# A change to a kernel

A Trainium2 kernel in raw Bass for eight cores. Each change is traced through the code before it is run; then its result is given, and at the end why.

## The inputs

From the reference program:

~~~python
D_MODEL = 1024
BATCH = 16
SEQ = 2048
DEPTH = 1
DEC_BATCH = 8
DEC_SEQ = 64
PAST_LEN = 4096
QBLK = 128
SB_HEADS = 8
SB_HEAD_DIM = 128
SB_WIDTH = SB_HEADS * SB_HEAD_DIM
POOL_WINDOWS = (2, 4, 8, 16)
POOL_GROUPS = len(POOL_WINDOWS)
POOL_WIDTH = D_MODEL
POOL_GROUP_DIM = POOL_WIDTH // POOL_GROUPS
POOL_BUF = max(POOL_WINDOWS) - 1
IN_COLS = 4 * SB_WIDTH + 2 * POOL_WIDTH + 2 * D_MODEL
EPS = 1e-6
def setup_inputs(seed: int = 0) -> dict:
    key = jax.random.key(seed)
    ks = jax.random.split(key, 13)
    f = jnp.float32
    nrm = lambda k, s, sc: jax.random.normal(k, s, f) * sc
    return {
        "x_prompt": nrm(ks[0], (BATCH, SEQ, D_MODEL), 1.0),
        "x_sample": nrm(ks[1], (DEC_BATCH, DEC_SEQ, D_MODEL), 1.0),
        "cache_k": nrm(ks[2], (DEPTH, DEC_BATCH, PAST_LEN, SB_HEADS, SB_HEAD_DIM), 1.0),
        "cache_v": nrm(ks[3], (DEPTH, DEC_BATCH, PAST_LEN, SB_HEADS, SB_HEAD_DIM), 1.0),
        "state_pool": nrm(ks[4], (DEPTH, DEC_BATCH, POOL_BUF, POOL_WIDTH), 1.0),
        "norm_g": 1.0 + nrm(ks[5], (DEPTH, D_MODEL), 0.05),
        "w_in": nrm(ks[6], (DEPTH, D_MODEL, IN_COLS), D_MODEL ** -0.5),
        "w_pool": nrm(ks[7], (DEPTH, POOL_GROUPS, POOL_GROUP_DIM, POOL_GROUP_DIM), POOL_GROUP_DIM ** -0.5),
        "pool_scale": 1.0 + nrm(ks[8], (DEPTH, POOL_WIDTH), 0.1),
        "w_br_a": nrm(ks[9], (DEPTH, SB_WIDTH, D_MODEL), SB_WIDTH ** -0.5),
        "w_br_b": nrm(ks[10], (DEPTH, POOL_WIDTH, D_MODEL), POOL_WIDTH ** -0.5),
        "w_out": nrm(ks[11], (DEPTH, D_MODEL, D_MODEL), D_MODEL ** -0.5),
        "final_g": 1.0 + nrm(ks[12], (D_MODEL,), 0.05),
    }
~~~

## The kernel

This version passes the check below. Parts that the changes do not touch are left out, as marked.

~~~python
import contextlib
from dataclasses import dataclass
import numpy as np
import concourse.bass as bass
import concourse.mybir as mybir
from concourse.bass_utils import run_bass_kernel_spmd
F32 = mybir.dt.float32
BF16 = mybir.dt.bfloat16
I32 = mybir.dt.int32
AF = mybir.ActivationFunctionType
ALU = mybir.AluOpType
D = 1024
KC = 8
NH = 8
POOLBUF = 15
SCALE = 128.0 ** -0.5
EPS = 1e-6
MASKV = -240.0
NXS = 11
NXL = 3
NO = 6
GS = 8
HALVES = [{0: [], 1: [0], 2: [1], 3: [2], 4: [3], 5: [4], 6: [5], 7: [6, 7]},
          {0: [0], 1: [1], 2: [2], 3: [3], 4: [4], 5: [5], 6: [], 7: [6, 7]}]
class Eng:
    def __init__(self, e):
        self.e = e
        self.had = {}
    def wait_ge(self, sem, value):
        if value > self.had.get(id(sem), 0):
            self.had[id(sem)] = value
            self.e.wait_ge(sem, value)
# ... lines 33 to 63 left out
def build_nc(NSEQ=2, T=2048, PAST=4096, DS=64):
    nc = bass.Bass("TRN2", target_bir_lowering=False)
    def IN(n, s):
        return nc.dram_tensor(n, s, F32, kind="ExternalInput").ap()
    def OUT(n, s):
        return nc.dram_tensor(n, s, F32, kind="ExternalOutput").ap()
# ... lines 70 to 90 left out
    TT = T // 128
    NPB = PAST // 128
    NCU = NPB // GS
    NQ = T // 512
    TX = T + DS
    LAST = NSEQ - 1
    offs = {"at": 16512}
    def alloc(name, shape, dt):
        nb = 2 if dt == BF16 else 4
        for d in shape[1:]:
            nb *= d
        at = (offs["at"] + 31) // 32 * 32
        offs["at"] = at + nb
        assert offs["at"] <= 229376, name
        return nc.alloc_sbuf_tensor_at(name, shape, dt, offset=at)
    ident_bf = alloc("ident_bf", [128, 128], BF16)
# ... lines 107 to 120 left out
    W = [alloc("W%d" % i, [128, KC, 4, 128], BF16) for i in range(3)]
    hT = alloc("hT", [128, KC, TX], BF16)
    GAT = alloc("GAT", [128, KC, TX], BF16)
    gb_at = (offs["at"] + 31) // 32 * 32
    GBT = alloc("GBT", [128, KC, TX], BF16)
# ... lines 126 to 128 left out
    kT = [alloc("kT0", [128, T], BF16)]
    vtok = [alloc("vtok0", [128, TT, 128], BF16)]
    kvst = [alloc("kvst%d" % i, [128, 2, 2, 128], F32) for i in range(2)]
    ktokb = alloc("ktokb", [128, 8, 128], BF16)
    part_b = offs["at"]
    U = alloc("U", [128, 2, 528], F32)
# ... lines 135 to 140 left out
    E = [alloc("E%d" % i, [128, 1024], F32) for i in range(2)]
# ... lines 142 to 148 left out
    kTc = [alloc("kTc%d" % i, [128, GS, 128], BF16) for i in range(NCU)]
    cst = [alloc("cst%d" % i, [128, GS, 128], BF16) for i in range(NCU)]
    offs["at"] = region
    wout = alloc("wout", [128, KC, D], BF16)
# ... lines 153 to 156 left out
    MT = alloc("MT", [128, KC, TX], BF16)
# ... lines 158 to 169 left out
    psZ = [nc.alloc_psum_tensor("psZ%d" % i, [128, 1024], F32) for i in range(2)]
    psO = nc.alloc_psum_tensor("psO", [128, 512], F32)
    psP = [nc.alloc_psum_tensor("psP%d" % i, [128, 512], F32) for i in range(3)]
    ps = [psZ[0][:, 0:512], psZ[0][:, 512:1024], psZ[1][:, 0:512], psZ[1][:, 512:1024], psO[:, :]] + [t[:, :] for t in psP]
    def pst(b):
        return ps[b].bitcast(BF16)
    def pst3(b):
        return pst(b).rearrange("p (k t) -> p k t", k=KC)
    w_in_v = w_in.rearrange("(kc p) c -> p kc c", p=128)
# ... lines 179 to 189 left out
    count = {}
    def tick(name):
        count[name] = count.get(name, 0) + 1
        return count[name] - 1
    def bank(b, signals=True):
        uses[b] += 1
        fills[b] += 1 if signals else 0
        return Use(b, uses[b] - 1, fills[b], b, uses[b] - 1)
    def z_bank(p, both):
        b = 2 * p
        uses[b] += 1
        fills[b] += 1
        if both:
            uses[b + 1] += 1
            return Use(b, uses[b] - 1, fills[b], b + 1, uses[b + 1] - 1)
        return Use(b, uses[b] - 1, fills[b], b, uses[b] - 1)
    def pj_bank():
        return bank(5 + tick("pj") % 3)
    def all_bank():
        return bank(tick("all") % 8)
    def add(kind, **kw):
        plan.append(Step(kind, **kw))
        return plan[-1]
    slot_units = [[], [], []]
    slot_next = [0, 0, 0]
    def new_unit(slot, src):
        q = slot_units[slot]
        u = Unit(slot, len(q), src, prev=q[-1] if q else None)
        q.append(u)
        return u
    PU, BU, MU = {}, {}, {}
# ... lines 221 to 228 left out
    def load_next(slot):
        if slot_next[slot] < len(slot_units[slot]):
            add("wload", u=slot_units[slot][slot_next[slot]])
            slot_next[slot] += 1
    stat_n = {"n": 0}
    def stat():
        stat_n["n"] += 1
        return (stat_n["n"] - 1) % 16
# ... lines 237 to 241 left out
    x_read = [(0, 0)] * (NXS + NXL)
    def plan_xin(s, tt, mt, w0=0):
        b = tick("xfirst") % NXS if s == 0 else NXS + tick("xlate") % NXL
        x_fill[b] += 1
        xin_q.append(add("xin", s=s, tt=tt, n=b, rows=128 if tt < TT else DS,
                         x=dict(fill=x_fill[b], mt=mt, sq=x_read[b][0], hn=x_read[b][1], w0=w0, pod=count.get("pout", 0))))
    def plan_stats(s, tt):
        xi = xin_q.pop(0)
        norm_q.append(add("nstat", s=s, tt=tt, rows=xi.rows, n=tick("norm"), j=stat(), x=dict(tr=tr_use, b=xi.n, fill=xi.x["fill"])))
        x_read[xi.n] = (0, count["norm"])
    def plan_square(k):
        xi = xin_q.pop(0)
        add("nsq", s=xi.s, tt=xi.tt, rows=xi.rows, n=tick("square"), j=k, x=dict(b=xi.n, fill=xi.x["fill"]))
        x_read[xi.n] = (count["square"], 0)
    def plan_norm(k):
        xi = xin_q.pop(0)
        norm_q.append(add("nmul", s=xi.s, tt=xi.tt, rows=xi.rows, n=tick("norm"), j=16 + k,
                          x=dict(tr=tr_use, b=xi.n, fill=xi.x["fill"], rs=count["factor"])))
        x_read[xi.n] = (0, count["norm"])
    def plan_turn(use=None):
        st = norm_q.pop(0)
        use = use or pj_bank()
        tr_use[st.n] = use
        tr_use["last"] = use
        add("ntr", s=st.s, tt=st.tt, rows=st.rows, n=st.n, use=use)
        add("norm_ev", s=st.s, tt=st.tt, rows=st.rows, use=use)
        hT_use[(st.s, st.tt)] = use
    ready = {}
    kvb_at = {}
    def group(kind, s, h, u, tc, t0, wd, key, last=False, j=0, **kw):
        hold = {}
        def first():
            hold["use"] = pj_bank()
            add(kind, s=s, h=h, u=u, tc=tc, t0=t0, wd=wd, half=0, j=j, use=hold["use"], x=dict(kw))
            if wd < 512:
                second()
        def second():
            add(kind, s=s, h=h, u=u, tc=tc, t0=t0, wd=wd, half=1, j=j, use=hold["use"], x=dict(kw))
            u.last = hold["use"]
            if last:
                load_next(u.slot)
        def evac():
            n = tick("kv") if kind == "skv" else 0
            add(kind + "_ev", s=s, h=h, tc=tc, t0=t0, wd=wd, j=j, n=n, use=hold["use"], x=dict(kw, kvb=kvb_at.get(n - 2, 0)))
            ready[key] = hold["use"]
        if wd < 512:
            return [("pe", 0.3, first), ("ev", 0.25, evac)]
        return [("pe", 0.87, first), ("pe", 0.87, second), ("ev", 0.7, evac)]
    def kv_group(s, h, u, t2, last):
        hold = {}
        def half(k):
            def f():
                if k == 0:
                    hold["use"] = pj_bank()
                add("kv", s=s, h=h, u=u, tt=2 * t2 + k, half=k, use=hold["use"])
                if k == 1:
                    u.last = hold["use"]
                    if last:
                        load_next(u.slot)
            return f
        def evac():
            n = tick("kv")
            add("kv_ev", s=s, h=h, tt=2 * t2, n=n, use=hold["use"], x=dict(kvb=kvb_at.get(n - 2, 0)))
            ready[("v", s, h, t2)] = kvb_at[n] = tick("kvb") + 1
        return [("pe", 0.87, half(0)), ("pe", 0.87, half(1)), ("ev", 0.7, evac)]
    def kt_group(s, h, g):
        hold = {}
        def tr():
            hold["use"] = pj_bank()
            add("kt", s=s, h=h, g=g, use=hold["use"], x=dict(src=ready[("v", s, h, 4 * g + 3)]))
        def evac():
            add("kt_ev", s=s, h=h, g=g, use=hold["use"])
            ready[("k", s, h, g)] = hold["use"]
        return [("pe!", 0.5, tr), ("ev", 0.7, evac)]
    def proj_groups(s, h):
        u = PU[(s, h)]
        out = []
        for tc in range(NQ):
            end = tc == NQ - 1 and s != LAST
            out.append(group("q", s, h, u, tc, 512 * tc, 512, ("q", s, h, tc)))
            out.append(kv_group(s, h, u, 2 * tc, False))
            out.append(kv_group(s, h, u, 2 * tc + 1, False))
            out.append(group("ga", s, h, u, tc, 512 * tc, 512, ("ga", s, h, tc), last=end))
            if tc % 2 == 1:
                out.append(kt_group(s, h, tc // 2))
        if s == LAST:
            out.append(group("q", s, h, u, NQ, T, DS, ("q", s, h, NQ)))
            out.append(group("sk", s, h, u, NQ, T, DS, ("sk", s, h)))
            out.append(group("ga", s, h, u, NQ, T, DS, ("ga", s, h, NQ)))
            out.append(group("skv", s, h, u, NQ, T, DS, ("skv", s, h), last=True))
        return out
    def b_chunks(s, half):
        cs = [(tc, 512 * tc, 512) for tc in range(NQ // 2 * (half % 2), NQ // 2 * (half % 2 + 1))]
        if s == LAST and half % 2 == 1:
            cs.append((NQ, T, DS))
        return cs
# ... lines 338 to 350 left out
                def pool(p=p, j=j, end=end):
                    x = dict(p, u=ready[("u", s, g, p["tc"], j)], lev=count.get("lev", 0), nfix=count.get("fix", 0),
                             zp_before=zp_of.get(p["n"] - 1), k=2 * p["n"] + j)
                    count["lev"] = x["lev"] + g + (1 if p["fix"] else 0)
                    if p["fix"]:
                        count["fix"] = x["nfix"] + 1
                    p["x%d" % j] = x
                    add("pool", s=s, g=g, j=j, x=x)
                    if end and j == 1:
                        load_next(u.slot)
                def pbf(p=p, j=j):
                    add("pbf", s=s, g=g, j=j, x=p["x%d" % j])
# ... lines 363 to 369 left out
                def zp(p=p, d=d, hold=hold):
                    hold["use"] = pj_bank()
                    zp_of[p["n"]] = hold["use"]
                    add("zp", s=s, g=g, j=d, use=hold["use"], x=p)
                def zpe(p=p, d=d, hold=hold):
                    add("zp_ev", s=s, g=g, j=d, use=hold["use"], x=dict(p, gb=gb_use[(s, 2 * g + d, p["tc"])]))
                    ready[("z", s)] = hold["use"]
# ... lines 377 to 386 left out
                def f(tc=tc, t0=t0, wd=wd, d=d):
                    use = pj_bank()
                    add("gb", s=s, u=u, j=d, g=g, t0=t0, wd=wd, use=use)
                    u.last = use
                    gb_use[(s, 2 * g + d, tc)] = use
# ... lines 392 to 394 left out
    def lump(s, h):
        x = dict(src=[ready[("ga", s, h, tc)] for tc in range(NQ + (1 if s == LAST else 0))])
        add("silu", s=s, h=h, wd=T + (DS if s == LAST else 0), x=x)
        silu_done[(s, h)] = tick("silu") + 1
        for half in HALVES[min(s, 1)][h]:
            for f in gate_groups(s, half):
                f()
    def head_pairs(s, h):
        out = []
        def unit(kb, a0, off, first, last):
            n = 512 - a0
            return dict(kb=kb, a0=a0, off=off, n=n, diag=kb >= 4 * c, dn=128, carry=not first, last=last, K=128, qn=n, groups=[kb])
# ... lines 407 to 415 left out
        if s == LAST:
            out.append(dict(kind="s", c=NQ, first=True, last=False, K=DS, n0=0, n1=DS,
                            units=[dict(kb=0, a0=0, off=0, n=DS, diag=True, dn=DS, carry=False, last=False, K=DS, qn=DS, groups=[0])]))
            for cu in range(0, NCU, 2):
                un = []
                for r in range(2):
                    grp = list(range(NPB - 1 - GS * (cu + r), NPB - 1 - GS * (cu + r + 1), -1))
                    un.append(dict(kb=0, a0=0, off=512 * r, n=512, diag=False, dn=0, carry=True, last=cu + r == NCU - 1, K=128,
                                   qn=DS, groups=grp, cu=cu + r))
                out.append(dict(kind="c", c=NQ, first=False, last=cu + 2 >= NCU, K=128, n0=0, n1=1024, units=un))
        for p in out:
            p.update(s=s, h=h)
# ... lines 428 to 433 left out
    def plan_attention(s):
        pairs = []
        for h in range(NH):
            pairs += head_pairs(s, h)
        S = len(pairs)
        p_base = count.get("pair", 0)
        first_of = {}
        for i, p in enumerate(pairs):
            first_of.setdefault(p["h"], i)
        chain = {}
        def a1(i):
            p = pairs[i]
            p["i"] = tick("pair")
            p["z"] = z_bank(p["i"] % 2, p["n1"] > 512)
            if p["first"]:
                chain["n"] = tick("chain")
                chain["u"] = 0
                add("zero", n=chain["n"], s=s, x=dict(hn=count["norm"], kind=p["kind"]))
            p["chain"] = chain["n"]
            for un in p["units"]:
                un["in"] = acc[p["chain"] % 2][chain["u"] % 3]
                un["out"] = acc[p["chain"] % 2][(chain["u"] + 1) % 3]
                chain["u"] += 1
            add("A1", x=p)
        def logw(i):
            p = pairs[i]
            for un in p["units"]:
                un["acc0"] = count.get("acc", 0)
                if not un["last"]:
                    count["acc"] = count.get("acc", 0) + 1
                if len(un["groups"]) > 1:
                    un["pre"] = tick("pre") + 1
            count["logw"] = count.get("logw", 0) + (2 if p["n1"] > 512 else 1)
            p["lw"] = pair_logw[p["i"]] = count["logw"]
            add("B", x=p)
            pair_acc[p["i"]] = count.get("acc", 0)
            if p["last"]:
                chain_end[p["chain"]] = (p["lw"], count.get("acc", 0))
        def av(i):
            p = pairs[i]
            if p["first"]:
                chain["o"] = bank(4, signals=False)
            p["o"] = chain["o"]
            add("C", x=p)
            if p["kind"] == "c" and p["last"]:
                cache_av[p["h"]] = p["i"] + 1
            if p["last"]:
                ready[("gat", s, p["c"])] = p["o"]
        def head_extras(h):
            gr = proj_groups(s, h + 1) if h + 1 < NH else []
            bg = [pool_groups(s, half) for half in HALVES[min(s, 1)][h]]
            flat = []
            for b in bg:
                flat += b
            out = []
            if not gr:
                return flat
            a = b = 0
            while a < len(gr) or b < len(flat):
                if b < len(flat) and b * max(len(gr) - 2, 1) <= a * len(flat):
                    out.append(flat[b])
                    b += 1
                elif a < len(gr):
                    out.append(gr[a])
                    a += 1
                else:
                    out.append(flat[b])
                    b += 1
            return out
        def cache_keys(h):
            for cu in range(NCU):
                add("cload", s=s, h=h, g=cu, j=0, x=dict(av=cache_av.get(h - 1), tr=tr_use["last"]))
        def cache_groups(s, h):
            out = []
            for cu in range(NCU):
                hold = {}
                def tr(cu=cu, hold=hold):
                    hold["use"] = pj_bank()
                    add("ct", s=s, h=h, g=cu, use=hold["use"])
                def evac(cu=cu, hold=hold):
                    add("ct_ev", s=s, h=h, g=cu, use=hold["use"])
                    ready[("kc", s, h, cu)] = hold["use"]
                    add("cload", s=s, h=h, g=cu, j=1, use=hold["use"])
                out.append([("pe", 0.5, tr), ("ev", 0.7, evac)])
            return out
        pe_q, ev_q = [], []
        state = {"spent": 0.0}
        def run_pe(target):
            while pe_q and state["spent"] < target - 0.2:
                eng, cost, f = pe_q.pop(0)
                if eng == "pe!":
                    while ev_q:
                        ev_q.pop(0)[2]()
                if eng != "ev" and eng != "bg":
                    f()
                    state["spent"] += cost
                else:
                    ev_q.append((eng, cost, f))
        def run_ev(budget):
            while pe_q and pe_q[0][0] in ("ev", "bg"):
                ev_q.append(pe_q.pop(0))
            while ev_q and budget > 0:
                eng, cost, f = ev_q.pop(0)
                f()
                budget -= cost
        def flush():
            while pe_q or ev_q:
                run_ev(1e9)
                if pe_q:
                    run_pe(state["spent"] + 0.3)
        def first_pool_weights():
            load_next(2)
            plan[-1].x = dict(hn=count["norm"], use=PU[(s, 0)].last)
            add("scales")
        lump(s, 0)
        window = {max(first_of[h] - 2, 0): h for h in range(NH)}
        start = 0
        total = 0.0
        a1(0)
        a1(1)
        add("E", x=pairs[0])
        add("SP", x=pairs[0])
        for i in range(S):
            h = pairs[i]["h"]
            if h == NH - 1 and i == first_of[h]:
                add("wout", s=s, x=dict(pair=p_base + i, kv=count["kv"]))
            if i in window:
                hw = window[i]
                ex = head_extras(hw)
                if s == LAST:
                    cg = cache_groups(s, hw)
                    for k, it in enumerate(cg):
                        ex.insert(min(len(ex), (6 + 3 * k) if hw < NH - 1 else 5 + 2 * k), it)
                    ex.insert(3 if hw < NH - 1 else 1, [("ev", 0.0, lambda hw=hw: cache_keys(hw))])
                if s == 0 and hw == 0:
                    ex.insert(5, [("bg", 0.0, first_pool_weights)])
                pe_q[:] = [pc for it in ex for pc in it]
                total = sum(pc[1] for pc in pe_q if pc[0] in ("pe", "pe!"))
                state["spent"] = 0.0
                start = i
                nh = (first_of[hw + 1] - 2 if hw + 1 < NH else S - 2) - start
            k = i - start
            if i + 1 < S:
# ... lines 577 to 581 left out
            if i + 1 < S:
                add("SP", x=pairs[i + 1])
            boundary = h + 1 < NH and i + 3 == first_of.get(h + 1, -1)
            if boundary:
                flush()
# ... lines 587 to 681 left out
    def run_pieces(pieces):
        for (eng, cost, f) in pieces:
            f()
    load_next(0)
    add("consts")
    for s in range(NSEQ):
# ... lines 688 to 699 left out
            def chunks_of(n):
                return len(prj) if n >= NQ else 4 * n + n // 2
# ... lines 702 to 723 left out
        else:
            add("seq", s=s, x=dict(out=last_out["u"]))
            for k, it in enumerate(prj):
                run_pieces(it)
                if k in (1, 2):
                    add("out_fin", x=late_outs[k - 1])
# ... lines 730 to 732 left out
        rest = plan_merge(s)
        late_outs = plan_out(s, s + 1 if s + 1 < NSEQ else None, *rest)
    totals = dict(count)
    st = contextlib.ExitStack()
    with st:
        def sem(name):
            return st.enter_context(nc.semaphore(name))
        full = [sem("bank%d_full" % b) for b in range(8)]
        free = [sem("bank%d_free" % b) for b in range(8)]
# ... lines 742 to 745 left out
        s_w = [sem("w%d_in" % i) for i in range(3)]
        s_uz = sem("uhist_zeroed")
        s_x = [sem("x%d_in" % i) for i in range(NXS + NXL)]
        s_square = sem("row_squares")
        s_factor = sem("row_factors")
        s_stat = sem("row_stats")
        s_hn = sem("hn_ready")
        s_spt = sem("spt_in")
        s_kvb = sem("kv_bf16")
        s_kv = [sem("kv%d_out" % i) for i in range(2)]
        s_c = [sem("cache%d_in" % i) for i in range(NCU)]
        s_silu = sem("silu_done")
        s_zero = sem("acc_zeroed")
        s_e = sem("exp_z")
        s_sp = sem("softplus")
        s_acc = sem("acc_added")
        s_tmp = sem("sums_added")
        s_pre = sem("sums_of_two")
        s_logw = sem("logw_ready")
# ... lines 765 to 779 left out
        def weights(w, u, cols):
            if u.slot == 0 and u.n == 0:
                for j in cols:
                    w.wait_ge(s_w0[j], 16)
            else:
                w.wait_ge(s_w[u.slot], 64 * (u.n if u.slot == 0 else u.n + 1))
        def y_stored(w, n):
            for i in range(NO):
                w.wait_ge(s_yo[i], 16 * ((n - i + NO - 1) // NO))
        def tensor(e):
            w = Eng(e)
            for p in plan:
# ... lines 792 to 811 left out
                elif p.kind in ("q", "ga", "sk", "u"):
                    col = {"q": 0, "sk": 1, "ga": 3, "u": p.j}[p.kind]
                    if p.half == 0:
                        t = hT_use[(p.s, min(4 * p.tc + 3, TT))]
                        weights(w, p.u, [col])
                        w.wait_ge(free[t.b], t.k + 1)
                        w.wait_ge(free[u.b], u.k)
                    for kc in range(4 * p.half, 4 * p.half + 4):
                        ins = e.matmul(ps[u.b][:, 0:p.wd], lhsT=W[p.u.slot][:, kc, col, :], rhs=hT[:, kc, p.t0:p.t0 + p.wd],
                                       start=kc == 0, stop=kc == KC - 1)
                    if p.half == 1:
                        ins.then_inc(full[u.b], 1)
                elif p.kind == "kv":
                    if p.half == 0:
                        weights(w, p.u, [1, 2])
                        w.wait_ge(free[u.b], u.k)
                    t = hT_use[(p.s, p.tt)]
                    w.wait_ge(free[t.b], t.k + 1)
                    for kc in range(KC):
                        ins = e.matmul(ps[u.b][:, 256 * p.half:256 * p.half + 256], lhsT=hT[:, kc, p.tt * 128:(p.tt + 1) * 128],
                                       rhs=W[p.u.slot][:, kc, 1:3, :].rearrange("p j c -> p (j c)"),
                                       start=kc == 0 and p.half == 0, stop=kc == KC - 1, skip_group_check=p.half == 1)
                    if p.half == 1:
                        ins.then_inc(full[u.b], 1)
                elif p.kind == "skv":
                    if p.half == 0:
                        w.wait_ge(free[u.b], u.k)
                    for kc in range(4 * p.half, 4 * p.half + 4):
                        ins = e.matmul(ps[u.b][0:DS, 0:256], lhsT=hT[:, kc, T:T + DS],
                                       rhs=W[p.u.slot][:, kc, 1:3, :].rearrange("p j c -> p (j c)"), start=kc == 0, stop=kc == KC - 1)
                    if p.half == 1:
                        ins.then_inc(full[u.b], 1)
                elif p.kind == "kt":
                    w.wait_ge(s_kvb, x["src"])
                    w.wait_ge(free[u.b], u.k)
                    for q in range(8):
                        ins = e.transpose(out=pst3(u.b)[:, q, :], in_=ktokb[:, q, :], identity=ident_bf[:])
                    ins.then_inc(full[u.b], 1)
                elif p.kind == "ct":
                    w.wait_ge(s_c[p.g], 16 * (2 * p.h + 1))
                    w.wait_ge(free[u.b], u.k)
                    for q in range(8):
                        ins = e.transpose(out=pst3(u.b)[:, q, :], in_=cst[p.g][:, q, :], identity=ident_bf[:])
                    ins.then_inc(full[u.b], 1)
                elif p.kind == "gb":
                    weights(w, p.u, [])
                    w.wait_ge(free[u.b], u.k)
                    for kc in range(KC):
                        ins = e.matmul(ps[u.b][:, 0:p.wd], lhsT=W[p.u.slot][:, kc, 2 + p.j, :], rhs=hT[:, kc, p.t0:p.t0 + p.wd],
                                       start=kc == 0, stop=kc == KC - 1)
                    ins.then_inc(full[u.b], 1)
                elif p.kind == "zp":
                    n = x["wd"]
# ... lines 865 to 871 left out
                elif p.kind == "A1":
                    z, K, s, h = x["z"], x["K"], x["s"], x["h"]
                    zt = psZ[z.b // 2]
                    u = ready[("q", s, h, x["c"])]
                    w.wait_ge(free[u.b], u.k + 1)
                    for un in x["units"]:
                        off, a0, qn = un["off"], un["a0"], un["qn"]
                        if off < 512:
                            w.wait_ge(free[z.b], z.k)
                        else:
                            w.wait_ge(free[z.b2], z.k2)
                        if x["kind"] == "p":
                            q = qT[h % 2][:, x["c"] * 512 + a0:(x["c"] + 1) * 512]
                        else:
                            q = qTs[h % 2][:, :]
                        for g, kb in enumerate(un["groups"]):
                            if x["kind"] == "p":
                                u = ready[("k", s, h, kb // 8)]
                                w.wait_ge(free[u.b], u.k + 1)
                                k_ap = kT[h % 2][:, kb * 128:(kb + 1) * 128]
                            elif x["kind"] == "s":
                                u = ready[("sk", s, h)]
                                w.wait_ge(free[u.b], u.k + 1)
                                k_ap = kTs[h % 2][:, :]
                            else:
                                u = ready[("kc", s, h, un["cu"])]
                                w.wait_ge(free[u.b], u.k + 1)
                                k_ap = kTc[un["cu"]][:, kb % 8, :]
                            fst = g == 0 and (off in (0, 512) or (off == 128 and x["n0"] == 128))
                            ins = e.matmul(zt[0:K, off + g * qn:off + (g + 1) * qn], lhsT=k_ap, rhs=q,
                                           start=fst, stop=True, skip_group_check=not fst)
                        if un["diag"]:
                            ins = e.matmul(zt[0:K, off:off + un["dn"]], lhsT=ident_bf[0:K, 0:K], rhs=maskneg[0:K, 0:un["dn"]],
                                           start=False, stop=True, skip_group_check=True)
                    ins.then_inc(full[z.b], 1)
                elif p.kind == "B":
# ... lines 908 to 910 left out
                    for c0 in range(0, x["n1"], 512):
                        w.wait_ge(s_sp, x["lw"] - (1 if c0 + 512 < x["n1"] else 0))
                        a, b = max(c0, x["n0"]), min(c0 + 512, x["n1"])
                        ins = e.matmul(zt[0:K, a:b], lhsT=negtri[0:K, 0:K], rhs=sp[0:K, a:b], start=False, stop=True,
                                       skip_group_check=True)
                        for un in x["units"]:
                            off, n, a0, qn, G = un["off"], un["n"], un["a0"], un["qn"], len(un["groups"])
                            if not c0 <= off < c0 + 512:
                                continue
                            if G > 1:
# ... lines 921 to 942 left out
                elif p.kind == "C":
# ... lines 944 to 947 left out
                    for un in x["units"]:
# ... lines 949 to 953 left out
                        for g, kb in enumerate(un["groups"]):
                            if x["kind"] == "p":
                                w.wait_ge(s_kvb, ready[("v", s, h, kb // 2)])
                                v_ap = vtok[h % 2][:, kb, :]
                            elif x["kind"] == "s":
# ... lines 959 to 961 left out
                            else:
                                w.wait_ge(s_c[un["cu"]], 16 * (2 * h + 2))
                                v_ap = cst[un["cu"]][:, kb % 8, :]
                            ins = e.matmul(ps[o.b][:, a0:a0 + qn], lhsT=v_ap, rhs=ATb[0:K, off + g * qn:off + (g + 1) * qn],
# ... lines 966 to 1088 left out
        def vector(e):
            w = Eng(e)
            ntmp = 0
            for p in plan:
                x, u = p.x, p.use
                if p.kind == "consts":
                    w.wait_ge(s_const, 1)
                    for g in range(4):
                        e.tensor_scalar(out=rc[:, g, :], in0=iotf[:], scalar1=float(2 ** (g + 1)), scalar2=None,
                                        op0=ALU.min).then_inc(s_constd, 1)
                    for g in range(4):
                        w.wait_ge(s_constd, g + 1)
# ... lines 1101 to 1124 left out
                elif p.kind == "norm_ev" and p.s > 0:
                    w.wait_ge(full[u.b], u.f)
                    e.tensor_copy(out=hT[:, :, p.tt * 128:p.tt * 128 + p.rows], in_=pst3(u.b)[:, :, 0:p.rows]).then_inc(free[u.b], 1)
                elif p.kind == "q_ev":
                    dst = qT[p.h % 2][:, p.t0:p.t0 + p.wd] if p.tc < NQ else qTs[p.h % 2][:, :]
                    w.wait_ge(full[u.b], u.f)
                    e.tensor_scalar(out=dst, in0=ps[u.b][:, 0:p.wd], scalar1=SCALE, scalar2=None, op0=ALU.mult).then_inc(free[u.b], 1)
                elif p.kind == "sk_ev":
                    w.wait_ge(full[u.b], u.f)
                    e.tensor_copy(out=kTs[p.h % 2][:, :], in_=ps[u.b][:, 0:DS]).then_inc(free[u.b], 1)
                elif p.kind == "ga_ev":
                    w.wait_ge(full[u.b], u.f)
                    e.tensor_copy(out=GAT[:, p.h, p.t0:p.t0 + p.wd], in_=ps[u.b][:, 0:p.wd]).then_inc(free[u.b], 1)
                elif p.kind == "kv_ev":
                    sl = p.n % 2
                    pv = ps[u.b].rearrange("p (t j c) -> p t j c", t=2, j=2)
                    w.wait_ge(s_kv[sl], 32 * (p.n // 2))
                    w.wait_ge(s_kvb, x["kvb"])
                    w.wait_ge(full[u.b], u.f)
                    e.tensor_copy(out=kvst[sl][:, :, :, :].rearrange("p j t c -> p t j c"), in_=pv).then_inc(free[u.b], 1)
                elif p.kind == "skv_ev":
                    sl = p.n % 2
                    w.wait_ge(s_kv[sl], 32 * (p.n // 2))
                    w.wait_ge(s_kvb, x["kvb"])
                    w.wait_ge(full[u.b], u.f)
                    e.tensor_copy(out=kvst[sl][0:DS, :, 0, :], in_=ps[u.b][0:DS, 0:256].rearrange("p (j c) -> p j c", j=2))
                    e.tensor_copy(out=vtoks[p.h % 2][0:DS, :], in_=ps[u.b][0:DS, 128:256]).then_inc(free[u.b], 1)
                elif p.kind == "kt_ev":
                    w.wait_ge(full[u.b], u.f)
                    e.tensor_copy(out=kT[p.h % 2][:, p.g * 1024:(p.g + 1) * 1024], in_=pst(u.b)).then_inc(free[u.b], 1)
                elif p.kind == "ct_ev":
                    w.wait_ge(full[u.b], u.f)
                    e.tensor_copy(out=kTc[p.g][:, :, :].rearrange("p g c -> p (g c)"), in_=pst(u.b)).then_inc(free[u.b], 1)
                elif p.kind == "u_ev":
                    w.wait_ge(s_pbf, 2 * x["p"]["n"] - 1 + p.j)
                    w.wait_ge(full[u.b], u.f)
                    e.tensor_copy(out=U[:, p.j, 16:16 + p.wd], in_=ps[u.b][:, 0:p.wd]).then_inc(free[u.b], 1)
                elif p.kind == "pbf":
                    g, n, k, j = x["g"], x["wd"], x["k"], p.j
                    f = POOLBUF if x["fix"] else 0
                    w.wait_ge(s_pool, k + 1)
                    if x["zp_before"] is not None:
                        w.wait_ge(full[x["zp_before"].b], x["zp_before"].f)
                    e.scalar_tensor_tensor(out=Pbf[:, j, f:n], in0=Sb[g % 2][:, 16 + f:16 + n], scalar=1.0 / 2 ** (g + 1),
# ... lines 1169 to 1176 left out
                elif p.kind == "B":
                    i, K = x["i"], x["K"]
                    sp = SPb[i % 2]
                    for un in x["units"]:
                        if un["last"] and len(un["groups"]) == 1:
                            continue
                        off, n, a0, qn, G = un["off"], un["n"], un["a0"], un["qn"], len(un["groups"])
                        if x["first"]:
                            w.wait_ge(s_zero, x["chain"] + 1)
                        w.wait_ge(s_sp, x["lw"] - (1 if off < 512 < x["n1"] else 0))
                        if G > 1:
                            I = un["in"]
# ... lines 1189 to 1244 left out
        def gpsimd(e):
            w = Eng(e)
            for p in plan:
                x = p.x
                if p.kind == "wload":
# ... lines 1250 to 1256 left out
                    for j, (src, c0) in enumerate(p.u.src):
                        e.dma_start(out=W[p.u.slot][:, :, j, :], in_=src[:, :, c0:c0 + 128]).then_inc(
                            s_w0[j] if p.u.slot == 0 and p.u.n == 0 else s_w[p.u.slot], 16)
                elif p.kind == "consts":
# ... lines 1261 to 1280 left out
                elif p.kind == "seq":
                    if x["out"] is not None:
                        w.wait_ge(full[x["out"].b], x["out"].f)
                    e.memset(Uhist[:], 0.0).then_inc(s_uz, 1)
# ... lines 1285 to 1292 left out
                        e.memset(a0[:, :].rearrange("p (k t) -> p k t", k=4)[:, 0:4:3, :], 0.0)
                        e.memset(a1[:, 256:384], 0.0)
                        e.memset(a2[:, 128:256], 0.0).then_inc(s_zero, 1)
                    else:
                        e.memset(a0[:, 0:DS], 0.0)
                        e.memset(a1[:, 0:DS], 0.0).then_inc(s_zero, 1)
                elif p.kind == "kv_ev":
                    sl = p.n % 2
                    w.wait_ge(free[p.use.b], p.use.k + 1)
                    e.tensor_copy(out=ktokb[:, p.tt % 8:p.tt % 8 + 2, :], in_=kvst[sl][:, 0, :, :])
                    e.tensor_copy(out=vtok[p.h % 2][:, p.tt:p.tt + 2, :], in_=kvst[sl][:, 1, :, :]).then_inc(s_kvb, 1)
                elif p.kind == "cload" and p.j == 0:
                    w.wait_ge(s_spt, 16)
                    w.wait_ge(full[x["tr"].b], x["tr"].f)
                    if p.h > 0:
                        w.wait_ge(s_av, x["av"])
                    e.dma_start(out=cst[p.g][:], in_=ckv[:, NPB - GS * (p.g + 1):NPB - GS * p.g, p.h, :]).then_inc(s_c[p.g], 16)
                elif p.kind == "cload":
                    w.wait_ge(full[p.use.b], p.use.f)
                    e.dma_start(out=cst[p.g][:], in_=cvv[:, NPB - GS * (p.g + 1):NPB - GS * p.g, p.h, :]).then_inc(s_c[p.g], 16)
                elif p.kind == "wout":
                    w.wait_ge(s_av, x["pair"])
                    for i in range(2):
                        w.wait_ge(s_kv[i], 32 * ((x["kv"] - i + 1) // 2))
                    for half in range(2):
                        e.dma_start(out=wout[:, :, half * 512:(half + 1) * 512],
                                    in_=wov[:, :, half * 512:(half + 1) * 512]).then_inc(s_wout, 16)
                elif p.kind == "pool":
                    g, n, k, j = x["g"], x["wd"], x["k"], p.j
                    L = 16 + n
                    w.wait_ge(free[x["u"].b], x["u"].k + 1)
                    w.wait_ge(s_uz, p.s + 1)
# ... lines 1325 to 1327 left out
                    w.wait_ge(s_pbf, k)
                    src, sh, lo, lev = U[:, j, :], 1, 1, x["lev"]
                    for lv in range(g + 1):
                        ins = e.tensor_tensor(out=Sb[lv % 2][:, lo:L], in0=src[:, lo:L], in1=src[:, lo - sh:L - sh], op=ALU.add)
                        src, sh, lo = Sb[lv % 2], 2 * sh, 2 * lo + 1
                        if lv < g or x["fix"]:
                            ins.then_inc(s_lev, 1)
# ... lines 1335 to 1338 left out
                    if x["fix"]:
                        w.wait_ge(s_constd, 8)
                        e.tensor_tensor(out=tfix[:, 0:POOLBUF], in0=src[:, 16:16 + POOLBUF], in1=rc[:, g, 0:POOLBUF],
                                        op=ALU.mult).then_inc(s_fix, 1)
                        w.wait_ge(s_fix, x["nfix"] + 1)
                        if x["zp_before"] is not None:
                            w.wait_ge(full[x["zp_before"].b], x["zp_before"].f)
                        e.tensor_tensor(out=Pbf[:, j, 0:POOLBUF], in0=tfix[:, 0:POOLBUF], in1=U[:, j, 16:16 + POOLBUF],
# ... lines 1347 to 1352 left out
        def sync(e):
            w = Eng(e)
            for p in plan:
# ... lines 1356 to 1364 left out
                elif p.kind == "xin":
# ... lines 1366 to 1368 left out
                    w.wait_ge(s_hn, x["hn"])
                    w.wait_ge(s_w0[1], x["w0"])
                    src = xs[:, :] if p.tt == TT else xp[p.s, p.tt * 128:(p.tt + 1) * 128, :]
                    e.dma_start(out=xt[p.n][0:p.rows, :], in_=src).then_inc(s_x[p.n], 16)
                elif p.kind == "kv_ev":
                    sl = p.n % 2
                    w.wait_ge(free[p.use.b], p.use.k + 1)
                    e.dma_start(out=kview[p.s][:, p.tt:p.tt + 2, p.h, :], in_=kvst[sl][:, 0, :, :]).then_inc(s_kv[sl], 16)
                    e.dma_start(out=vview[p.s][:, p.tt:p.tt + 2, p.h, :], in_=kvst[sl][:, 1, :, :]).then_inc(s_kv[sl], 16)
                elif p.kind == "skv_ev":
                    sl = p.n % 2
                    w.wait_ge(free[p.use.b], p.use.k + 1)
                    e.dma_start(out=k_s[:, p.h * 128:(p.h + 1) * 128], in_=kvst[sl][0:DS, 0, 0, :]).then_inc(s_kv[sl], 16)
                    e.dma_start(out=v_s[:, p.h * 128:(p.h + 1) * 128], in_=kvst[sl][0:DS, 1, 0, :]).then_inc(s_kv[sl], 16)
                elif p.kind == "fgload":
                    w.wait_ge(s_mt, p.n)
                    e.dma_start(out=fg_bc[:], in_=final_g.partition_broadcast(128)).then_inc(s_fg, 16)
                elif p.kind == "xload":
                    n = x["n"]
                    w.wait_ge(s_mt, x["mt"])
                    w.wait_ge(s_yo[n % NO], 16 * (n // NO))
                    e.dma_start(out=ob[n % NO][0:x["rows"], :], in_=x["src"]).then_inc(s_xo[n % NO], 16)
                elif p.kind == "out_fin":
                    n = x["n"]
# ... lines 1393 to 1397 left out
            for i in range(2):
                e.wait_ge(s_kv[i], 32 * ((totals["kv"] - i + 1) // 2))
            for i in range(NO):
                e.wait_ge(s_yo[i], 16 * ((totals["otile"] - i + NO - 1) // NO))
# ... lines 1402 to 1408 left out
_NC_CACHE = {}
def kernel(x_prompt, x_sample, cache_k, cache_v, state_pool, norm_g, w_in, w_pool, pool_scale, w_br_a, w_br_b, w_out, final_g):
# ... lines 1411 to 1414 left out
    DB, DS, _ = x_sample.shape
    PAST = cache_k.shape[2]
    NSEQ = B // n
# ... lines 1418 to 1433 left out
    R = res.results
# ... lines 1435 to 1446 left out
~~~

## The check

Each version is built for the chip and then run in the instruction-level simulator with its race detector on. The run must end, and the outputs must be finite and agree with the reference within bounds. A version can fail by a data race, a semaphore race, a deadlock, NaN or inf, wrong values, a read of memory that it has not written, or a refusal by the build. The simulator fills memory that was never written with NaN and refuses most reads of bytes that still belong to an earlier tile.

## Change 1, to the kernel above

~~~diff
--- before.py
+++ after.py
@@ -267,6 +267,8 @@
         add("norm_ev", s=st.s, tt=st.tt, rows=st.rows, use=use)
         hT_use[(st.s, st.tt)] = use
     ready = {}
+    kt_done = {"n": 0}
+    last_z = {}
     kvb_at = {}
     def group(kind, s, h, u, tc, t0, wd, key, last=False, j=0, **kw):
         hold = {}
@@ -301,18 +303,14 @@
             return f
         def evac():
             n = tick("kv")
-            add("kv_ev", s=s, h=h, tt=2 * t2, n=n, use=hold["use"], x=dict(kvb=kvb_at.get(n - 2, 0)))
+            add("kv_ev", s=s, h=h, tt=2 * t2, n=n, use=hold["use"], x=dict(kvb=kvb_at.get(n - 2, 0), kt=kt_done["n"]))
             ready[("v", s, h, t2)] = kvb_at[n] = tick("kvb") + 1
         return [("pe", 0.87, half(0)), ("pe", 0.87, half(1)), ("ev", 0.7, evac)]
     def kt_group(s, h, g):
-        hold = {}
         def tr():
-            hold["use"] = pj_bank()
-            add("kt", s=s, h=h, g=g, use=hold["use"], x=dict(src=ready[("v", s, h, 4 * g + 3)]))
-        def evac():
-            add("kt_ev", s=s, h=h, g=g, use=hold["use"])
-            ready[("k", s, h, g)] = hold["use"]
-        return [("pe!", 0.5, tr), ("ev", 0.7, evac)]
+            add("kt", s=s, h=h, g=g, n=tick("turned"), x=dict(src=ready[("v", s, h, 4 * g + 3)], z=last_z.get((s, h - 2))))
+            ready[("k", s, h, g)] = kt_done["n"] = count["turned"]
+        return [("bg", 0.0, tr)]
     def proj_groups(s, h):
         u = PU[(s, h)]
         out = []
@@ -445,6 +443,7 @@
             p = pairs[i]
             p["i"] = tick("pair")
             p["z"] = z_bank(p["i"] % 2, p["n1"] > 512)
+            last_z[(s, p["h"])] = p["z"]
             if p["first"]:
                 chain["n"] = tick("chain")
                 chain["u"] = 0
@@ -506,15 +505,11 @@
         def cache_groups(s, h):
             out = []
             for cu in range(NCU):
-                hold = {}
-                def tr(cu=cu, hold=hold):
-                    hold["use"] = pj_bank()
-                    add("ct", s=s, h=h, g=cu, use=hold["use"])
-                def evac(cu=cu, hold=hold):
-                    add("ct_ev", s=s, h=h, g=cu, use=hold["use"])
-                    ready[("kc", s, h, cu)] = hold["use"]
-                    add("cload", s=s, h=h, g=cu, j=1, use=hold["use"])
-                out.append([("pe", 0.5, tr), ("ev", 0.7, evac)])
+                def tr(cu=cu):
+                    add("ct", s=s, h=h, g=cu, n=tick("turned"), x=dict(z=last_z.get((s, h - 1))))
+                    ready[("kc", s, h, cu)] = count["turned"]
+                    add("cload", s=s, h=h, g=cu, j=1, n=count["turned"])
+                out.append([("bg", 0.0, tr)])
             return out
         pe_q, ev_q = [], []
         state = {"spent": 0.0}
@@ -556,14 +551,14 @@
         for i in range(S):
             h = pairs[i]["h"]
             if h == NH - 1 and i == first_of[h]:
-                add("wout", s=s, x=dict(pair=p_base + i, kv=count["kv"]))
+                add("wout", s=s, x=dict(pair=p_base + i, kv=count["kv"], kvb=count["kvb"]))
             if i in window:
                 hw = window[i]
                 ex = head_extras(hw)
                 if s == LAST:
                     cg = cache_groups(s, hw)
                     for k, it in enumerate(cg):
-                        ex.insert(min(len(ex), (6 + 3 * k) if hw < NH - 1 else 5 + 2 * k), it)
+                        ex.insert(min(len(ex), (9 + 3 * k) if hw < NH - 1 else 6 + 2 * k), it)
                     ex.insert(3 if hw < NH - 1 else 1, [("ev", 0.0, lambda hw=hw: cache_keys(hw))])
                 if s == 0 and hw == 0:
                     ex.insert(5, [("bg", 0.0, first_pool_weights)])
@@ -752,6 +747,7 @@
         s_hn = sem("hn_ready")
         s_spt = sem("spt_in")
         s_kvb = sem("kv_bf16")
+        s_turn = sem("keys_turned")
         s_kv = [sem("kv%d_out" % i) for i in range(2)]
         s_c = [sem("cache%d_in" % i) for i in range(NCU)]
         s_silu = sem("silu_done")
@@ -841,18 +837,6 @@
                                        rhs=W[p.u.slot][:, kc, 1:3, :].rearrange("p j c -> p (j c)"), start=kc == 0, stop=kc == KC - 1)
                     if p.half == 1:
                         ins.then_inc(full[u.b], 1)
-                elif p.kind == "kt":
-                    w.wait_ge(s_kvb, x["src"])
-                    w.wait_ge(free[u.b], u.k)
-                    for q in range(8):
-                        ins = e.transpose(out=pst3(u.b)[:, q, :], in_=ktokb[:, q, :], identity=ident_bf[:])
-                    ins.then_inc(full[u.b], 1)
-                elif p.kind == "ct":
-                    w.wait_ge(s_c[p.g], 16 * (2 * p.h + 1))
-                    w.wait_ge(free[u.b], u.k)
-                    for q in range(8):
-                        ins = e.transpose(out=pst3(u.b)[:, q, :], in_=cst[p.g][:, q, :], identity=ident_bf[:])
-                    ins.then_inc(full[u.b], 1)
                 elif p.kind == "gb":
                     weights(w, p.u, [])
                     w.wait_ge(free[u.b], u.k)
@@ -886,16 +870,14 @@
                             q = qTs[h % 2][:, :]
                         for g, kb in enumerate(un["groups"]):
                             if x["kind"] == "p":
-                                u = ready[("k", s, h, kb // 8)]
-                                w.wait_ge(free[u.b], u.k + 1)
+                                w.wait_ge(s_turn, 16 * ready[("k", s, h, kb // 8)])
                                 k_ap = kT[h % 2][:, kb * 128:(kb + 1) * 128]
                             elif x["kind"] == "s":
                                 u = ready[("sk", s, h)]
                                 w.wait_ge(free[u.b], u.k + 1)
                                 k_ap = kTs[h % 2][:, :]
                             else:
-                                u = ready[("kc", s, h, un["cu"])]
-                                w.wait_ge(free[u.b], u.k + 1)
+                                w.wait_ge(s_turn, 16 * ready[("kc", s, h, un["cu"])])
                                 k_ap = kTc[un["cu"]][:, kb % 8, :]
                             fst = g == 0 and (off in (0, 512) or (off == 128 and x["n0"] == 128))
                             ins = e.matmul(zt[0:K, off + g * qn:off + (g + 1) * qn], lhsT=k_ap, rhs=q,
@@ -1149,12 +1131,6 @@
                     w.wait_ge(full[u.b], u.f)
                     e.tensor_copy(out=kvst[sl][0:DS, :, 0, :], in_=ps[u.b][0:DS, 0:256].rearrange("p (j c) -> p j c", j=2))
                     e.tensor_copy(out=vtoks[p.h % 2][0:DS, :], in_=ps[u.b][0:DS, 128:256]).then_inc(free[u.b], 1)
-                elif p.kind == "kt_ev":
-                    w.wait_ge(full[u.b], u.f)
-                    e.tensor_copy(out=kT[p.h % 2][:, p.g * 1024:(p.g + 1) * 1024], in_=pst(u.b)).then_inc(free[u.b], 1)
-                elif p.kind == "ct_ev":
-                    w.wait_ge(full[u.b], u.f)
-                    e.tensor_copy(out=kTc[p.g][:, :, :].rearrange("p g c -> p (g c)"), in_=pst(u.b)).then_inc(free[u.b], 1)
                 elif p.kind == "u_ev":
                     w.wait_ge(s_pbf, 2 * x["p"]["n"] - 1 + p.j)
                     w.wait_ge(full[u.b], u.f)
@@ -1299,6 +1275,7 @@
                 elif p.kind == "kv_ev":
                     sl = p.n % 2
                     w.wait_ge(free[p.use.b], p.use.k + 1)
+                    w.wait_ge(s_turn, 16 * x["kt"])
                     e.tensor_copy(out=ktokb[:, p.tt % 8:p.tt % 8 + 2, :], in_=kvst[sl][:, 0, :, :])
                     e.tensor_copy(out=vtok[p.h % 2][:, p.tt:p.tt + 2, :], in_=kvst[sl][:, 1, :, :]).then_inc(s_kvb, 1)
                 elif p.kind == "cload" and p.j == 0:
@@ -1308,10 +1285,11 @@
                         w.wait_ge(s_av, x["av"])
                     e.dma_start(out=cst[p.g][:], in_=ckv[:, NPB - GS * (p.g + 1):NPB - GS * p.g, p.h, :]).then_inc(s_c[p.g], 16)
                 elif p.kind == "cload":
-                    w.wait_ge(full[p.use.b], p.use.f)
+                    w.wait_ge(s_turn, 16 * p.n)
                     e.dma_start(out=cst[p.g][:], in_=cvv[:, NPB - GS * (p.g + 1):NPB - GS * p.g, p.h, :]).then_inc(s_c[p.g], 16)
                 elif p.kind == "wout":
                     w.wait_ge(s_av, x["pair"])
+                    w.wait_ge(s_kvb, x["kvb"])
                     for i in range(2):
                         w.wait_ge(s_kv[i], 32 * ((x["kv"] - i + 1) // 2))
                     for half in range(2):
@@ -1375,6 +1353,17 @@
                     w.wait_ge(free[p.use.b], p.use.k + 1)
                     e.dma_start(out=kview[p.s][:, p.tt:p.tt + 2, p.h, :], in_=kvst[sl][:, 0, :, :]).then_inc(s_kv[sl], 16)
                     e.dma_start(out=vview[p.s][:, p.tt:p.tt + 2, p.h, :], in_=kvst[sl][:, 1, :, :]).then_inc(s_kv[sl], 16)
+                elif p.kind == "kt":
+                    if x["z"] is not None:
+                        w.wait_ge(full[x["z"].b], x["z"].f)
+                    w.wait_ge(s_kvb, x["src"])
+                    e.dma_start_transpose(out=kT[p.h % 2][:, p.g * 1024:(p.g + 1) * 1024].rearrange("p (q t) -> p q t", q=8),
+                                          in_=ktokb[:, :, :].rearrange("p q d -> p (q d)")).then_inc(s_turn, 16)
+                elif p.kind == "ct":
+                    if x["z"] is not None:
+                        w.wait_ge(full[x["z"].b], x["z"].f)
+                    w.wait_ge(s_c[p.g], 16 * (2 * p.h + 1))
+                    e.dma_start_transpose(out=kTc[p.g][:, :, :], in_=cst[p.g][:, :, :].rearrange("p q d -> p (q d)")).then_inc(s_turn, 16)
                 elif p.kind == "skv_ev":
                     sl = p.n % 2
                     w.wait_ge(free[p.use.b], p.use.k + 1)
~~~

### Trace

1. The hunks in order.
 - Planner state: `kt_done` and `last_z` are new. `kv_ev` carries `kt=kt_done["n"]`.
 - `kt_group` loses its bank and its `kt_ev`. It becomes one "bg" piece with `n=tick("turned")`.
 - `a1` records `last_z[(s, h)]`.
 - `cache_groups` loses its bank and `ct_ev`. `ct` takes a `turned` number, and `cload` j=1 carries `n`.
 - `wout` carries `kvb`. The `ct` insertion points move to 9+3k and 6+2k.
 - One semaphore is added, `s_turn`.
 - The tensor engine loses both transposes, and A1 waits on `s_turn`. The vector engine loses both evacuations.
 - GpSimd gains waits on `s_turn` (in `kv_ev` and `cload`) and on `s_kvb` (in `wout`).
 - Sync issues `dma_start_transpose` into kT and kTc, each adding 16 to `s_turn`.

2. Are the new operands legal? The source is `ktokb` as [128, 1024] BF16 in SBUF, and `cst` likewise. The destinations are [128, 8, 128] BF16 views in SBUF. `rearrange("p (q t) -> p q t")` keeps partitions in dim 0. The Trainium skill's DMA page wants a hardware-DGE issuer, a 2-byte dtype, a partition count that is a multiple of 16 and an SBUF destination. Sync, BF16 and 128 satisfy these. Block q of the result holds key dimension d on partitions and token t on the free axis, which is what A1 slices with `kb * 128` and `kb % 8`. No fault here.

3. Does `kt` read `ktokb` before it is written? `src=ready[("v", s, h, 4 * g + 3)]` is the cumulative `kvb` number of the last of the block's tiles' pairs. "bg" and "ev" pieces share `ev_q` in order, so that `kv_ev` is planned earlier. Sync waits `s_kvb >= src`, incremented by the second GpSimd copy. The write of the next block is held by `w.wait_ge(s_turn, 16 * x["kt"])` in `kv_ev`. With the first `kt`, `turned` is 1, so the following `kv_ev` waits for 16. Two `kt` steps of one head are therefore chained: `kt` 1 needs `s_kvb` values posted after `s_turn` reached 16.

4. Who still reads kT when `kt` of head h writes it? Head h-2 read the same buffer. The wait is on `full[z.b]` for `last_z[(s, h-2)]`. The window of head h-1 opens at `first_of[h-1] - 2`; the calls `a1(0)`, `a1(1)` indicate a lead of two, which places A1 of the last pair of h-2 before that point, though lines 577 to 581 are left out. A1 increments `full[z.b]` on its last matmul, and matmuls finish in program order. For sequence 1, heads 0 and 1 have no z. There `s_kvb` depends on `kv` matmuls, queued on the tensor engine behind sequence 0's A1 steps. This write is ordered.

5. Who still reads kTc when `ct` of head h writes it? The wait on `last_z[(s, h-1)]` covers the cache pairs of head h-1, the last pairs of that head. For head 0 z is None and only `s_c[g] >= 16` holds it. That load waited on `s_spt` and `full[tr]`. The earlier users of those bytes sit in left-out allocation lines, so no finding is taken from it.

6. Do the removed blocks strand a wait? `kt_ev` and `ct_ev` gave `free` increments, but their `pj_bank()` calls are gone too, so `uses` and `fills` no longer count them. A1's old `free` waits became `s_turn` waits. The old `cload` wait on `full` became `s_turn >= 16 * p.n`. `wout` gets `s_kvb >= kvb`, which covers the GpSimd reads of kvst. All counts refer to earlier plan steps, so each engine walking the plan in order meets no cycle in printed lines.

7. Is one semaphore enough for transposes in flight? `s_turn` is shared by all of them, and waits ask for intermediate multiples of 16. For the two `kt` of a head, step 3 shows a chain. For `ct` the question is what makes `ct` k+1 wait until `ct` k has finished. Its sync waits are `full[z]`, the same z for all four, and `s_c[p.g] >= 16 * (2 * p.h + 1)`, one key load each. Those four key loads are all issued by `cache_keys` before any `ct`. Neither wait mentions `s_turn`.

8. Numbers for the last head. PAST 4096 gives NPB 32 and NCU 4. Before it, `turned` is 16 (sequence 0) + 16 (sequence 1) + 7 × 4 = 60. The four `ct` of head 7 are numbers 61 to 64. GpSimd waits for 976, 992, 1008 and 1024 before each value load, and A1 waits for the same values. With the earlier 60 done, the count stands at 960. Sync can issue `ct` 61 and then 62, as all four keys have landed and z is full.

9. Could something between them close this? GpSimd blocks at `cload` j=1 on 976, but that holds GpSimd, not sync. For earlier heads, items between two `ct` may be `kv` groups, whose sync `kv_ev` waits for `free`; this follows vector's `kvb` wait of two groups before, so it is at best a loose chain. For head 7, `head_extras` returns only pool pieces, as `gr` is empty. No printed sync branch handles `pool`, `pbf` or `zp` (parts of sync are left out). Nothing printed orders 61 before 62.

10. Does the sync queue order them instead? The Trainium skill's DMA page says completion is not FIFO per issuing engine: each DMA's engines post their own increments, and with two DMAs on one semaphore a wait for the first can be filled by the second's early posts. So 976 may be met by, say, 10 posts of `ct` 61 and 6 of `ct` 62. GpSimd would then load values into `cst[0]` while the transpose still reads keys there, and A1 for cu 0 could read an unfinished kTc. The passing code gives such streams separate semaphores: `s_c[i]`, `s_x[i]`, `s_kv[i]`.

11. Remaining places. The stream rule on transposes is kept in the printed code, as both kinds go through sync. `kt` beside `ct` shares `s_turn` in the same way. Space does not grow. Dropping PE cost shifts pacing only; lines 577 to 581 are left out.

12. Weighing. The shared counter is on the path of every cache head and certain in structure for head 7: a wait at 976 that increments of two unordered transposes can meet. The data race on `cst` and kTc is its consequence. Refusal by the build is less likely, and a pass would need the detector to treat one queue's DMA completions as ordered. The forecast is a semaphore race on `s_turn`.

Verdict before the run: it fails with a semaphore race (chance of passing: 29 in 100).

### Result

The version failed with a semaphore race.

~~~text
SemaphoreRace: Pool (I-24418) waits for semaphore $147 keys_turned >= 304, which can be met by SP (I-25847) (incremented it to 304) and also by SP (I-25852) (incremented it to 320): on hardware the wait may pass after either.
~~~

## Trying a fix

Steps 7 and 10 found it: Pool's `keys_turned` >= 304 is 16 × 19, and SP's I-25852 is transpose 20, unordered behind 19. Each transpose must await its predecessors. `wout` likewise gets a wait for the `kt` reads of `ktokb`.

~~~diff
--- before.py
+++ after.py
@@ -552,5 +552,5 @@
             h = pairs[i]["h"]
             if h == NH - 1 and i == first_of[h]:
-                add("wout", s=s, x=dict(pair=p_base + i, kv=count["kv"], kvb=count["kvb"]))
+                add("wout", s=s, x=dict(pair=p_base + i, kv=count["kv"], kvb=count["kvb"], kt=kt_done["n"]))
             if i in window:
                 hw = window[i]
@@ -1291,4 +1291,5 @@
                     w.wait_ge(s_av, x["pair"])
                     w.wait_ge(s_kvb, x["kvb"])
+                    w.wait_ge(s_turn, 16 * x["kt"])
                     for i in range(2):
                         w.wait_ge(s_kv[i], 32 * ((x["kv"] - i + 1) // 2))
@@ -1358,4 +1359,5 @@
                         w.wait_ge(full[x["z"].b], x["z"].f)
                     w.wait_ge(s_kvb, x["src"])
+                    w.wait_ge(s_turn, 16 * p.n)
                     e.dma_start_transpose(out=kT[p.h % 2][:, p.g * 1024:(p.g + 1) * 1024].rearrange("p (q t) -> p q t", q=8),
                                           in_=ktokb[:, :, :].rearrange("p q d -> p (q d)")).then_inc(s_turn, 16)
@@ -1364,4 +1366,5 @@
                         w.wait_ge(full[x["z"].b], x["z"].f)
                     w.wait_ge(s_c[p.g], 16 * (2 * p.h + 1))
+                    w.wait_ge(s_turn, 16 * p.n)
                     e.dma_start_transpose(out=kTc[p.g][:, :, :], in_=cst[p.g][:, :, :].rearrange("p q d -> p (q d)")).then_inc(s_turn, 16)
                 elif p.kind == "skv_ev":
~~~

`p.n` starts at 0, so it counts the earlier transposes. Each new one is issued only after their increments, and every wait on `s_turn` then has one meaning. All awaited work stands earlier in the plan, so no cycle arises. Space is unchanged. The remaining risk is a data race that this message hid, likely on `kTc` for head 0, whose bytes other tiles may have used before. That risk weighs less than the closed fault. Chance of passing: 77 in 100.

The patched version passed the check.

The pass confirms that the two waits on sync close the race; the patched version was not run on a chip. They cure it with more order than needed. "Each transpose must await its predecessors" is too strong: by the rule, a separate counter for each cache block and one for the `kt` steps would also serve. Overlap between transposes is given up, and sync holds its later work during each wait. The `wout` hunk rests on left-out allocation lines, and no run tested it alone.

## Why change 1 failed

The Trainium skill's DMA page gives the rule: completion is not FIFO per issuing engine, and two DMAs in flight on one semaphore can fill a wait early. An increment that a wait did not count is safe once it is ordered after the wait, or after the counted ones; transpose 20's was ordered after neither. Before the change, the transposes ran in order on the tensor engine, guarded by `full` and `free` of their banks.

A chip could be harmed too: the page measured stale data from such sharing, and values could overwrite `cst` mid-transpose. That is not run.

The trace in hindsight. Steps 7 to 10 decided it, and they hold: one `s_turn` for all transposes, and no ordering between successive `ct`. Recounted, 16 + 16 + 28 = 60 holds, and 960 and 976 follow. The checker met the fault earlier, in head 0's window of sequence 1, long before the head 7 case worked in step 8. Step 9 left earlier heads as a loose chain at best, and the result shows that nothing orders this pair. The chain that step 3 gives for the two `kt` of a head holds only where no `ct` is in flight, as in sequence 0: in sequence 1 the increments of a `ct` can fill the wait in `kv_ev`, as step 11 notes for the shared counter. The data race of step 10 was not reported by either run; the patched version orders the counts it would follow from. Steps 4, 5 and 11 rested in part on left-out lines; the passing run reports no fault there.

To carry over. When compute-engine work moves onto DMAs that signal one common semaphore, check for each intermediate wait that every increment it does not count is ordered after the wait or after the increments it counts. A wait before the next DMA is issued gives this order, and a separate semaphore removes the need for it; otherwise the count may mix both.
